# Transformer trunk layers with differential and forgetting attention, gating and RMS normalisation

A Trainium2 kernel in Tile, and a series of changes to it. Each change is traced through the code, then its result is given.

Each layer projects normalised activations, held as high and low parts in `acts`, into keys, queries, values and gates with TensorE matmuls that accumulate in PSUM. Attention runs over eight head pairs, where pairs 0 to 3 combine two softmax maps and pairs 4 to 7 add a cumulated forget bias loaded from `cscr` into `cb` tiles. Two Python generators, `attention` and `fills`, are interleaved by `layer` on the modelled clock `pe.t`, and keys in `box` tell attention which operands exist. The code order that results fixes the order in which tiles of one tag take their slots, and the build adds the waits between engines and DMAs. Head outputs go through `oscr` in DRAM to the output projection, which ends the layer.

## The inputs

The reference program's inputs, by name, type and shape:

~~~text
x: float32 [1, 1024, 1024]
meta_tokens: float32 [16, 1024]
norm_gain: float32 [2, 1024]
w_in: float32 [2, 1024, 4104]
forget_bias: float32 [2, 8]
lambda_q1: float32 [2, 64]
lambda_k1: float32 [2, 64]
lambda_q2: float32 [2, 64]
lambda_k2: float32 [2, 64]
subln_gain: float32 [2, 128]
w_out: float32 [2, 1024, 1024]
final_gain: float32 [1024]
~~~

## The kernel

This version passes the check below. Parts that the changes do not touch are left out, as marked.

~~~python
import math
from contextlib import ExitStack
import concourse.bass as bass
import concourse.tile as tile
from concourse import mybir
from concourse._compat import with_exitstack
F32 = mybir.dt.float32
F32R = mybir.dt.float32r
BF16 = mybir.dt.bfloat16
I32 = mybir.dt.int32
AF = mybir.ActivationFunctionType
ALU = mybir.AluOpType
P = 128
D = 1024
KT = D // P
N_META = 16
SEQ = 1024
T = N_META + SEQ
HD = 64
RMS_EPS = 1e-6
SUBLN_EPS = 1e-5
BIG = 1e30
SCALE = HD ** -0.5
BS = [0, 80, 208, 336, 464, 592, 720, 848, 976]
BE = BS[1:] + [T]
NB = 9
CS = [0, 336, 720]
CE = [336, 720, T]
CW = 384
WB, XB, QB, EB, AB, GB, OB, TCB = 8, 4, 8, 6, 2, 3, 3, 3
MW = 512
TB, SB = 2, 3
HIA = [1, 1, 0, 1, 1, 1, 1, 1, 0, 1, 1, 0]
LOP = [1, 1, 1, 1, 1, 1, 0, 0, 0, 1, 1, 0]
ORDER = ("k0 q0 k1 q1 | g0 k2 v1 q2 | g1 k3 q3 | g2 v2 k4 q4 | g3 k5 q5 | g4 v3 h k6 q6 | k7 q7 g5 | "
         "g6 g7")
START = "T0 S0 N0 x2 S1 T1 N1 v v v v v v S2 T2 N2 v v v v v v"
COL, TRAN, TURN = 0.458e-3, 0.109, 0.088
LS, LSC, LT, L1S, LROT, LFOX = ((1.9, 0.0033), (3.4, 0.0042)), 0.7, 2.4, 4.87, 8.0, 5.61
OT1, OT2, OT3, OW, OL = 2.46, 4.57, 2.54, 7.53, 4.52
CMAX, SLACK, RMIN, RMAX, STEP, FR0, FR1 = 3.17, 0.4, 0.03, 2.52, 2, 2, 2
COST = {"k": 11.4, "q": 11.4, "g": 11.4, "v": 25.7, "h": 0.0}
FADD = [0.0, 0.0, 0.0, 0.0, 0.0, 0.0, 0.0, 20.0]
ATT = [26.3] * 4 + [36.0] * 4
DQ, DK, DV, DG, FQ, FK, FV, FF, FG = 0, 512, 1024, 1536, 2048, 2560, 3072, 3584, 3592
C_ID, C_U, C_DM, C_DM0 = 0, 128, 256, 256 + T
C_END = C_DM0 + 80
SHUF = list(range(8, 16)) + list(range(8)) + list(range(16, 32))
def pieces(n):
    k = -(-n // 512)
    w = -(-n // k)
    w += w % 2
    out, a = [], 0
    while a < n:
        b = min(n, a + w)
        out.append((a, b))
        a = b
    return out
@with_exitstack
def trunk_kernel(ctx, tc, x, meta, norm_gain, w_in, fbias, lq1, lk1, lq2, lk2,
# ... lines 61 to 63 left out
    cp = ctx.enter_context(tc.tile_pool(name="cp", bufs=1))
    sb = ctx.enter_context(tc.tile_pool(name="sb", bufs=1))
    ps = ctx.enter_context(tc.tile_pool(name="ps", bufs=1, space=bass.MemoryType.PSUM))
    dr = ctx.enter_context(tc.tile_pool(name="dr", bufs=1, space=bass.MemoryType.DRAM))
    dma = nc.sync.dma_start
    ident = cp.tile([P, P], F32, name="ident")
    cb16 = cp.tile([P, 2 * P], BF16, name="cb16")
    identb, trib = cb16[:, 0:P], cb16[:, P:2 * P]
    dm = cp.tile([P, MW], BF16, name="dm")
    dm0 = cp.tile([P, 80], BF16, name="dm0")
    for t, r, a in ((dm, 64, MW - 64), (dm0, N_META, N_META)):
        nc.gpsimd.memset(t, 0.0)
        nc.gpsimd.memset(t[0:r, a:], BIG)
    ng = cp.tile([P, depth, KT], F32, name="ng")
    sg = cp.tile([P, depth], F32, name="sg")
    fb = cp.tile([P, depth, 8], F32, name="fb")
    ones = cp.tile([P, 1], F32, name="ones")
    nc.vector.memset(ones, 1.0)
    zero1 = cp.tile([P, 1], F32, name="zero1")
    nc.vector.memset(zero1, 0.0)
    neglam = cp.tile([P, depth], F32, name="neglam")
    sgs = [cp.tile([P, 1], F32, name=f"sgs{l}") for l in range(depth)]
    fgc = cp.tile([P, KT], F32, name="fgc")
    qls = [[cp.tile([P, CE[c] - CS[c]], F32R, name=f"ql{c}{s}") for s in range(2)]
           for c in range(3)]
    ats = [cp.tile([P, 2 * CW + 192], F32R, name=f"at{i}") for i in range(AB)]
    AH, AL = 128, CW + 192
    dma(out=ident, in_=cst[:, C_ID:C_ID + P])
    for t in ats:
        nc.gpsimd.memset(t[:, 0:AH].bitcast(F32), 0.0)
        nc.gpsimd.memset(t[:, AL - 64:AL].bitcast(F32), 0.0)
    for c in range(3):
        for s in range(2):
            nc.gpsimd.memset(qls[c][s][64 - 64 * s:128 - 64 * s, :].bitcast(F32), 0.0)
    nc.scalar.activation(zero1, zero1, AF.Copy)
    def st(tag, w, dt=F32, bufs=None):
        bufs = bufs or {"tc": TCB}.get(tag, 3)
        return sb.tile([P, w], dt, name=tag, tag=tag, bufs=bufs)
    def big(tag, bufs, dt=F32):
        return sb.tile([P, T], dt, name=tag, tag=tag, bufs=bufs)
# ... lines 104 to 123 left out
    hscr = dr.tile([KT, P, T], F32, name="hscr")
    oscr = dr.tile([depth, 3, KT, P, CW], F32, name="oscr")
    nscr = dr.tile([depth, 4, T], F32, name="nscr")
    cscr = dr.tile([depth, 8, T], F32, name="cscr")
# ... lines 128 to 131 left out
        def add(self, kind, t):
            self.t += t + TURN * (kind != self.kind)
            self.kind = kind
        def scored(self):
            self.evicted = self.evicted[1:] + [max(self.t, self.evicted[-1]) + LSC]
    pe = Clock()
    const = {}
    when = {}
    def mm(o, a, b, start, stop, passes=1):
        n = math.prod(b.shape[1:])
        nc.tensor.matmul(o, a, b, start=start, stop=stop)
        pe.add(b.dtype == BF16, max(n * passes * COL, 0.056))
    def tr(o, a, idn):
        nc.tensor.transpose(o, a, idn)
        pe.add(2, TRAN)
    def drive(steps):
        t0 = pe.t
        for _ in steps:
            if pe.t == t0:
                pe.t += 0.5
            t0 = pe.t
    def rsqrt_small(xs, n, rows):
        i = sb.tile([P, 36], I32, name="rsi", tag="rsi", bufs=1)
        y = sb.tile([P, 36], I32, name="rsy", tag="rsy", bufs=2)
        t = sb.tile([P, 36], F32, name="rst", tag="rst", bufs=1)
# ... lines 157 to 165 left out
    def proj_ps(tag="pj"):
        return ps.tile([P, 512], F32, name=tag, tag=tag, bufs={"pj": 2, "sc": SB, "tp": TB}[tag])
    def att_ps():
        return ps.tile([P, 512], F32, name="tp", tag="tp", bufs=TB)
    def bcast_rows(rs, c):
        pt = proj_ps()
        for b in range(3):
            j = 3 * c + b
            n = BE[j] - BS[j]
            o = BS[j] - CS[c]
            mm(pt[:, o:o + n], rs[:n, b:b + 1].to_broadcast([n, P]), ident[:n, :n], True, True, 4)
        return pt
# ... lines 178 to 192 left out
    def load_w(src, k, cols):
        n = sum(b - a for a, b in cols)
        kk = 2 if n == P else 1
        sg_ = sb.tile([P, kk, n], F32, name="wst", tag="wst", bufs=XB)
# ... lines 197 to 201 left out
        hi = sb.tile([P, kk, n], F32R, name="whi", tag="whi", bufs=WB)
        lo = sb.tile([P, kk, n], F32R, name="wlo", tag="wlo", bufs=WB)
# ... lines 204 to 211 left out
    def load_w_all(src, cols):
        out_, k = [], 0
        while k < KT:
            r = load_w(src, k, cols)
            out_ += r
            k += len(r)
        return out_
    def skip(l, c):
        return N_META if l == depth - 1 and c == 0 else 0
    def mtile(ws, act, c, box, o=0):
        w = CE[c] - CS[c]
        while act[c] is None:
            yield True
        hi, lo = act[c]
        pt = proj_ps()
        box.append(pt)
        n = 0
        for k in range(KT):
            wh, wl = ws[k]
            for a, b in ((wh, hi), (wl, hi), (wh, lo)):
                mm(pt[:, o:w], a, b[:, k, o:w], n == 0, n == 3 * KT - 1)
                n += 1
            if k % STEP == STEP - 1 and k < KT - 1:
                yield
    def hc_tiles():
        a = sb.tile([P, 9 * 256], F32, name="hc", tag="v", bufs=3)
        b = sb.tile([P, T], F32, name="hcb", tag="kt", bufs=4)
        return a, b
    def hc_view(hc, c, k):
        w = CE[c] - CS[c]
        a, b = hc
        return a[:, k * w:(k + 1) * w] if k < 6 else b[:, (k - 6) * w:(k - 5) * w]
    def hc_load(hc, c):
        w = CE[c] - CS[c]
        for t_, lo, hi in ((hc[0], 0, 6), (hc[1], 6, 8)):
            dma(out=t_[:, 0:(hi - lo) * w].rearrange("p (k w) -> p k w", w=w),
                in_=hscr[lo:hi, :, CS[c]:CE[c]].rearrange("k p w -> p k w"))
    def hc_store(hc, c):
        w = CE[c] - CS[c]
        for t_, lo, hi in ((hc[0], 0, 6), (hc[1], 6, 8)):
            dma(out=hscr[lo:hi, :, CS[c]:CE[c]].rearrange("k p w -> p k w"),
                in_=t_[:, 0:(hi - lo) * w].rearrange("p (k w) -> p k w", w=w))
    def act_tiles(c):
        w = CE[c] - CS[c]
        hi = sb.tile([P, KT, w], F32R, name=f"acth{c}", tag=f"acth{c}", bufs=1)
        lo = sb.tile([P, KT, w], F32R, name=f"actl{c}", tag=f"actl{c}", bufs=1)
        return hi, lo
    def make_hn(l, c, hc, rs):
        w = CE[c] - CS[c]
        pt = bcast_rows(rs, c)
        rb = st("tc", CW)
        nc.scalar.activation(rb[:, :w], pt[:, :w], AF.Copy)
        hi, lo = act_tiles(c)
        for k in range(KT):
            norm_piece(l, k, hc_view(hc, c, k), rb[:, :w], hi[:, k, :], lo[:, k, :])
        return hi, lo
# ... lines 268 to 295 left out
    def first_turn(c, xts):
# ... lines 297 to 299 left out
        for k in range(KT):
            pt = ps.tile([P, 512], F32, name="sc", tag="sc", bufs=SB)
# ... lines 302 to 314 left out
    def first_norm(c, hs, rs):
        w = CE[c] - CS[c]
        pt = bcast_rows(rs, c)
        rb = st("gs", CW, bufs=GB)
        nc.scalar.activation(rb[:, :w], pt[:, :w], AF.Copy)
        hi, lo = act_tiles(c)
        for k in range(KT):
            norm_piece(0, k, hs[k], rb[:, :w], hi[:, k, :], lo[:, k, :])
        return hi, lo
    def norm_piece(l, k, src, rb, hi, lo):
        t = st("tc", CW)
        w = src.shape[-1]
        nc.vector.scalar_tensor_tensor(t[:, :w], src, ng[:, l, k:k + 1], rb, ALU.mult, ALU.mult)
        nc.scalar.activation(hi, t[:, :w], AF.Copy)
        eng = nc.gpsimd if k % 2 else nc.vector
        eng.tensor_tensor(lo, t[:, :w], hi.bitcast(F32), ALU.subtract)
    def rotate(pt, c, scale, o=0):
        a, b = CS[c] + o, CE[c]
        w = b - a
        rt = sb.tile([P, T], F32, name="cb", tag="cb", bufs=2)[:, 0:2 * w]
# ... lines 335 to 345 left out
    def split(hi, lo, src, scale=1.0):
        nc.scalar.activation(hi, src, AF.Copy, scale=scale)
        if scale == 1.0:
            nc.vector.tensor_tensor(lo, src, hi.bitcast(F32), ALU.subtract)
        else:
            nc.vector.scalar_tensor_tensor(lo, src, scale, hi.bitcast(F32), ALU.mult, ALU.subtract)
    def halves(s):
        return slice(64 * s, 64 * s + 64), slice(64 - 64 * s, 128 - 64 * s)
# ... lines 354 to 372 left out
    def q_unit(l, p, acts, box):
# ... lines 374 to 376 left out
        for c in range(3):
# ... lines 378 to 388 left out
            for s in range(2):
                r, ro = halves(s)
                split(qq[s][r, o:w], ql[s][r, o:w], src[r, o:w], scale)
                nc.gpsimd.tensor_scalar(qq[s][ro, o:w], qq[s][r, o:w].bitcast(F32), 1.0, 1.0,
                                        ALU.mult, ALU.mult)
            box["q", p, c] = (qq, ql)
            when["q", p, c] = pe.t + (LROT if diff else LFOX)
            yield
    def v_unit(l, u, acts, box):
        diff = u < 2
        v0 = (DV if diff else FV) + (u % 2) * 256
        cols = [(v0, v0 + 256)]
        n = 256
        ff = u == 2
        if ff:
            cols.append((FF, FF + 8))
            n = 264
        while u and box.get("vp", 0) < 2 * u - 1:
            yield True
        ws = load_w_all(w_in[l], cols)
        vt = [sb.tile([P, NB, 256], F32R, name="v", tag="v", bufs=3) for _ in range(2)]
        if ff:
            z = st("ffz", NB * 8, bufs=1)
            nc.vector.memset(z, 0.0)
        for j in range(NB):
            c = j // 3
            while acts[c] is None:
                yield True
            hi, lo = acts[c]
            sz = BE[j] - BS[j]
            pad = 64 if j == NB - 1 else 0
            o = BS[j] - CS[c] - pad
            m = sz + pad
            pt = proj_ps()
            i = 0
            for k in range(KT):
                wh, wl = ws[k]
                for a, b in ((hi, wh), (hi, wl), (lo, wh)):
                    mm(pt[:m, :n], a[:, k, o:o + m], b[:, :n], i == 0, i == 3 * KT - 1)
                    i += 1
                if k == 3:
                    yield
            for s in range(2):
                src = pt[pad:m, s * P:(s + 1) * P]
                if pad:
                    nc.gpsimd.memset(vt[s][0:pad, j, :].bitcast(F32), 0.0)
                if diff:
                    vh, vl = vt[s][pad:m, j, 0:P], vt[s][pad:m, j, P:2 * P]
                else:
                    src = src.rearrange("p (h d) -> p h d", h=2)
                    vv = vt[s][pad:m, j, :].rearrange("p (h x d) -> p h x d", h=2, x=2)
                    vh, vl = vv[:, :, 0, :], vv[:, :, 1, :]
                split(vh, vl, src, 1.0 if diff else 0.5)
            if ff:
                nc.vector.tensor_tensor(z[:sz, j * 8:(j + 1) * 8], pt[pad:m, 256:264],
                                        fb[:sz, l, :], ALU.add)
            box["v", 2 * u, j], box["v", 2 * u + 1, j] = vt
            when["v", 2 * u, j] = when["v", 2 * u + 1, j] = pe.t + 2.0
            if ff and j == NB - 1:
                box["lf"] = log_forget(l, z)
            yield
    def log_forget(l, z):
        n = NB * 8
        az = st("tc", CW)[:, :n]
        nc.vector.scalar_tensor_tensor(az, z, -1.0, z, ALU.mult, ALU.max)
        e = st("tc", CW)[:, :n]
        nc.scalar.activation(e, az, AF.Exp, scale=-1.0)
        d = st("tc", CW)[:, :n]
        nc.vector.tensor_scalar(d, e, 2.0, None, ALU.add)
        nc.vector.reciprocal(d, d)
        s = az
        nc.vector.tensor_tensor(s, e, d, ALU.mult)
        w = d
        nc.vector.tensor_tensor(w, s, s, ALU.mult)
        q = e
        nc.vector.tensor_scalar(q, w, 1.0 / 15, None, ALU.mult)
        for i in (13, 11, 9, 7, 5, 3):
            nc.vector.scalar_tensor_tensor(q, q, 1.0 / i, w, ALU.add, ALU.mult)
        nc.vector.scalar_tensor_tensor(q, q, 1.0, s, ALU.add, ALU.mult)
        nc.vector.tensor_scalar(z, z, 0.0, None, ALU.min)
        nc.vector.scalar_tensor_tensor(z, q, -2.0, z, ALU.mult, ALU.add)
        def cumulate():
            crow = big("cb", 2)
            upper = st("tc", CW)
            dma(out=upper[:, 0:P], in_=cst[:, C_U:C_U + P])
            for c in range(3):
                pt = proj_ps("sc")
                for j in range(3 * c, 3 * c + 3):
                    sz = BE[j] - BS[j]
                    o = BS[j] - CS[c]
                    mm(pt[:8, o:o + sz], z[:sz, j * 8:(j + 1) * 8], upper[:sz, :sz], True, True, 4)
                for j in range(3 * c, 3 * c + 3):
                    o = BS[j] - CS[c]
                    sz = BE[j] - BS[j]
                    prev = crow[:8, BS[j] - 1:BS[j]] if j else zero1[:8, :]
                    nc.vector.tensor_scalar(crow[:8, BS[j]:BE[j]], pt[:8, o:o + sz], prev, None,
                                            ALU.add)
            dma(out=cscr[l], in_=crow[:8, :])
        return cumulate
    def gate(l, p, acts, box):
        g0 = (DG if p < 4 else FG) + (p % 4) * P
        ws = load_w_all(w_in[l], [(g0, g0 + P)])
        parts = 1 if p < 4 else 2
        def finished(p, c):
            return sum((p, c, s) in box["fin"] for s in range(parts))
        def load_o(p, c):
            n = finished(p, c)
            if not n:
                return ()
            w = CE[c] - CS[c]
            o = st("ta", CW, F32, OB)
            dma(out=o[0:n * P // parts, :w], in_=oscr[l, c, p, 0:n * P // parts, 0:w])
            return (o,) * n
        for c in range(3):
            w = CE[c] - CS[c]
            while box["kept"] >= (GB - 1 if p == 7 and c else GB):
                yield True
            mb, c0 = [], skip(l, c)
            yield from mtile(ws, acts, c, mb, c0)
            there = load_o(p, c)
            pt = mb[0]
            th = st("tc", CW)
            nc.scalar.activation(th[:, c0:w], pt[:, c0:w], AF.Tanh, scale=0.5)
            keep = len(there) < parts
            g = st("gs", CW, bufs=GB) if keep else th
            nc.vector.scalar_tensor_tensor(g[:, c0:w], th[:, c0:w], 1.0, pt[:, c0:w],
                                           ALU.add, ALU.mult)
            if there:
                o = there[0][0:len(there) * P // parts, c0:w]
                nc.gpsimd.tensor_tensor(o, o, g[0:o.shape[0], c0:w], ALU.mult)
                dma(out=oscr[l, c, p, 0:o.shape[0], c0:w], in_=o)
                box["done"]["g", c] = pe.t + 2.0
            if keep:
                box["kept"] += 1
                box["gs", p, c] = g
            yield
    def scores(kt, q, s, j, ext, bias, tri, l=None):
        pad = 64 if j == NB - 1 else 0
        sz = BE[j] - BS[j]
        m = sz + pad
        c = j // 3
        qq, ql = q
        q = slice(BS[j] - pad - CS[c], BE[j] - CS[c])
        rows = slice(0, m)
        e = big("e", EB)
        mn = st("mn", 4, bufs=6)
        pcs = pieces(ext)
        for i, (a, b) in enumerate(pcs):
            pt = ps.tile([P, 512], F32, name="sc", tag="sc", bufs=SB)
            b2 = max(b, 256) if len(pcs) == 1 else b
            mm(pt[:m, :b2 - a], qq[s][:, q], kt[s][:, a:b2], True, False)
            last = tri and i == len(pcs) - 1
            mm(pt[:m, :b2 - a], ql[s][:, q], kt[s][:, a:b2], False, not last)
            if last:
                mm(pt[:m, BS[j] - a:b - a], identb[:m, :m], trib[:m, pad:pad + sz], False, True)
            pe.scored()
            least = 3e38 if i == 0 else mn[rows, i - 1:i]
            if tri or i == len(pcs) - 1:
                nc.vector.tensor_tensor_reduce(
                    e[rows, a:b], pt[rows, :b - a], bias(a, b)[rows, :], op0=ALU.add, op1=ALU.min,
                    scale=1.0, scalar=least, accum_out=mn[rows, i:i + 1])
            else:
                nc.vector.tensor_scalar(e[rows, a:b], pt[rows, :b - a], 1.0, least, ALU.mult,
                                        ALU.min, accum_out=mn[rows, i:i + 1])
        if l is None:
            l = st("ls", 2, bufs=6)[:, 0:1]
        nc.scalar.activation(e[rows, :ext], e[rows, :ext], AF.Exp, scale=-1.0,
                             bias=mn[rows, len(pcs) - 1:len(pcs)], accum_out=l[rows, :])
        return e, l, rows
    class Unit:
        def __init__(self, l, p, s, c, box):
            self.l, self.p, self.s, self.c, self.box = l, p, s, c, box
            self.w = CE[c] - CS[c]
            self.at = {}
            self.tiles = (6, 8, 7) if c == 2 else range(3 * c, 3 * c + 3)
            self.nblk = 3 * c + 3
            self.diff = p < 4
            self.ev = {}
            self.ready = 0.0
            self.begun = False
        def score_steps(self):
            return [(j, m) for j in self.tiles for m in range(2 if self.diff else 1)]
        def score(self, j, m):
            l, ext = self.l, BE[j]
            if j == self.tiles[-1] and (m if self.diff else self.s):
                self.box["sc_ok"].add((self.p, self.c))
            kt = self.box["k", self.p, self.c]
            q = self.box["q", self.p, self.c]
            if not self.diff:
                cb = self.box["cb", self.s]
                e, l, rows = scores(kt, q, self.s, j, ext, lambda a, b: cb[:, a:b], True)
                r = st("rl", 2, bufs=6)
                nc.vector.reciprocal(r[rows, 0:1], l[rows, :])
                nc.gpsimd.tensor_scalar(e[rows, :ext], e[rows, :ext], r[rows, 0:1], 1.0,
                                        ALU.mult, ALU.mult)
                self.at[j] = e, rows
                self.ready = max(self.ready, pe.t + LS[0][0] + LS[0][1] * ext)
                return
            l0 = self.box["l0"][:, self.p, j:j + 1]
            def bias(a, b):
                return dm0[:, a:b] if j == 0 else dm[:, MW - ext + a:MW - ext + b]
            e, ls, rows = scores(kt, q, m, j, ext, bias, False, l0 if m == 0 else None)
            if m == 0:
                r = st("rl", 2, bufs=6)
                nc.gpsimd.tensor_scalar(r[rows, 0:1], l0[rows, :], neglam[rows, l:l + 1], 1.0,
                                        ALU.mult, ALU.mult)
                self.e0 = e, r
                return
            e0, r = self.e0
            nc.vector.reciprocal(r[rows, 1:2], ls[rows, :])
            nc.vector.tensor_tensor(r[rows, 1:2], r[rows, 1:2], r[rows, 0:1], ALU.mult)
            nc.vector.scalar_tensor_tensor(e0[rows, :ext], e[rows, :ext], r[rows, 1:2],
                                           e0[rows, :ext], ALU.mult, ALU.add)
            self.at[j] = e0, rows
            self.ready = max(self.ready, pe.t + LS[1][0] + LS[1][1] * ext)
        def pad(self, j):
            return 64 if j == NB - 1 else 0
        def groups(self):
            n = self.nblk
            return [(j,) for j in range(n - 2)] + [(n - 2, n - 1)]
        def transp(self, g):
            c, w = self.c, self.w
            tp = att_ps()
            n0 = BS[max(g[0], 3 * c)] - CS[c]
            kz = BE[g[0]] - BS[g[0]]
            for i in self.tiles:
                e, rows = self.at[i]
                o = BS[i] - CS[c] - self.pad(i)
                for j in g:
                    if i >= j:
                        oo = o if j == g[0] else w
                        k0 = BS[j] - self.pad(j)
                        tr(tp[:kz, oo:oo + BE[i] - CS[c] - o], e[rows, k0:k0 + kz],
                           ident[rows, rows])
            n1 = w if len(g) == 1 else w + BE[g[1]] - BS[g[1]] + self.pad(g[1])
            t = ats[self.box["at"] % AB]
            self.box["at"] += 1
            ah, al = (t[:kz, x:x + n1 - n0] for x in (AH, AL))
            nc.scalar.activation(ah, tp[:kz, n0:n1], AF.Copy)
            nc.vector.tensor_tensor(al, tp[:kz, n0:n1], ah.bitcast(F32), ALU.subtract)
            ready = pe.t + LT
            if c and g[0] < 3 * c or g[0] == 0:
                self.ev[g[0]] = (n0, ah, al, ready)
            else:
                z = max(256 - (w - n0), 0)
                self.ev[g[0]] = (n0 - z, *(t[:kz, x - z:x + w - n0] for x in (AH, AL)), ready)
            if len(g) == 2:
                two = []
                for x in (AH, AL):
# ... lines 638 to 641 left out
        def av(self, j):
            w = self.w
            kz = BE[j] - BS[j] + self.pad(j)
            if j == 0:
                self.po = ps.tile([P, 512], F32, name="po", tag="po", bufs=1)
            n1, ah, al, _ = self.ev.pop(j)
            v = self.box["v", self.p, j]
            if self.diff:
                vh, vl = v[:kz, j, 0:P], v[:kz, j, P:2 * P]
                prods = ((vh, ah), (vl, ah), (vh, al))
            else:
                vs = v[:kz, j, self.s * P:(self.s + 1) * P]
                prods = ((vs, ah), (vs, al))
            o = self.po[:, n1:w]
            if len(ah.shape) == 3:
                o = o.rearrange("p (x w) -> p x w", x=2)
            for n, (a, b) in enumerate(prods):
                mm(o, a, b, j == 0 and n == 0, j == self.nblk - 1 and n == len(prods) - 1)
        def finish(self):
            l, p, c, w, po = self.l, self.p, self.c, self.w, self.po
            g = self.box.get(("gs", p, c))
            o = st("ta", CW, F32, OB)
            late = []
            if self.diff:
                hr = slice(0, P)
                nc.scalar.activation(o[:, :w], po[:, :w], AF.Copy, scale=sgs[l][:, 0:1])
                sq = st("ta", CW, F32, OB)
                nc.scalar.activation(sq[:, :w], po[:, :w], AF.Square)
                late.append((pe.t + L1S, lambda: head_sums(sq, c, p, self.box)))
            else:
                hr = slice(64 * self.s, 64 * self.s + 64)
                lo = st("ta", CW, F32, OB)
                nc.scalar.activation(lo[0:64, :w], po[64:128, :w], AF.Copy)
                nc.vector.tensor_tensor(o[hr, :w], po[0:64, :w], lo[0:64, :w], ALU.add)
            if g is not None:
                c0 = skip(l, c)
                nc.gpsimd.tensor_tensor(o[hr, c0:w], o[hr, c0:w], g[hr, c0:w], ALU.mult)
            dma(out=oscr[l, c, p, hr, 0:w], in_=o[hr, :w])
            self.box["fin"].add((p, c, self.s))
            if self.diff or self.s:
                self.box["kept"] -= g is not None
                self.box["done"][p, c] = pe.t
            return late
    def head_sums(sq, c, p, box):
        box["sums"] += 1
        pt = proj_ps("sc")
        for b in range(3):
            j = 3 * c + b
            a = BE[j] - P - CS[c] if j == NB - 1 else BS[j] - CS[c]
            mm(pt[:, b:b + 1], sq[:, a:a + P], ones, True, True, 4)
        nc.vector.tensor_copy(box["ms"][:, p, 3 * c:3 * c + 3], pt[:, 0:3])
    def attention(l, box):
        units = [Unit(l, p, s, c, box) for p in range(8) for c in range(3)
                 for s in range(1 if p < 4 else 2)]
        def score(u, step):
            if not u.begun:
                u.begun = True
                if u.c == 0 and u.s == 0:
                    box["sp"] = u.p
                    for s in range(0 if u.diff else 2):
                        cb = box["cb", s] = big("cb", 2)
                        h = 2 * (u.p - 4) + s
                        dma(out=cb, in_=cscr[l, h:h + 1, :].to_broadcast([P, T]))
            u.score(*step)
        late = []
        todo = units[0].score_steps()
        yield 0.0, ("k", 0, 0)
        yield 0.0, ("q", 0, 0)
        while todo:
            yield pe.evicted[0], None
            score(units[0], todo.pop(0))
        for i, u in enumerate(units):
            nx = units[i + 1] if i + 1 < len(units) else None
            todo = nx.score_steps() if nx else []
            free = EB - 3
            if nx and nx.diff:
                free = 2 * free - 1
            if nx and nx.p != u.p and not nx.diff:
                free = 0
            gs = u.groups()
            n = len(gs)
            seq = [("t", g) for g in gs[:TB]]
            for i, g in enumerate(gs):
                seq += [("a", j) for j in g]
                if i + TB < n:
                    seq.append(("t", gs[i + TB]))
            nt = 0
            yield u.ready, ("v", u.p, 0)
            box["vp"] = u.p
            for k, (what, j) in enumerate(seq):
                if late and pe.t >= late[0][0]:
                    late.pop(0)[1]()
                    yield 0.0, None
                if what == "t":
                    u.transp(j)
                    nt += 1
                else:
                    yield u.ev[j][3], ("v", u.p, j)
                    u.av(j)
                yield 0.0, None
                if todo and (nt == n or (free > 0 and nt >= FR0 and k % FR1 == FR1 - 1)):
                    free -= 1
                    yield 0.0, ("k", nx.p, nx.c)
                    yield pe.evicted[0], ("q", nx.p, nx.c)
                    score(nx, todo.pop(0))
                    yield 0.0, None
            for t0, f in late:
                yield t0, None
                f()
            late = u.finish()
            while todo:
                yield 0.0, ("k", nx.p, nx.c)
                yield pe.evicted[0], ("q", nx.p, nx.c)
                score(nx, todo.pop(0))
                yield 0.0, None
        for t0, f in late:
            yield t0, None
            f()
    def head_norms(l, box):
        while box["sums"] < 12:
            yield True
        v, l0 = st("msv", 36, bufs=1), box["l0"].rearrange("p h j -> p (h j)")
        nc.vector.scalar_tensor_tensor(v, l0, SUBLN_EPS, l0, ALU.mult, ALU.mult)
        nc.vector.scalar_tensor_tensor(v, box["ms"].rearrange("p h j -> p (h j)"), 1.0 / P, v,
                                       ALU.mult, ALU.add)
        rs = rsqrt_small(v, 36, P)
        def turn():
            pt = proj_ps("sc")
            tr(pt[:36, 0:P], rs, ident)
            rt = st("tc", CW)[:, 0:P]
            nc.scalar.activation(rt[:36, :], pt[:36, 0:P], AF.Copy)
            for h in range(4):
                for j0, j1 in ((0, 1), (1, 8), (8, 9)):
                    n = BE[j0] - BS[j0]
                    dma(out=nscr[l, h, BS[j0]:BE[j1 - 1]].rearrange("(j t) -> j t", t=n),
                        in_=rt[9 * h + j0:9 * h + j1, P - n if j0 == NB - 1 else 0:
                               P if j0 == NB - 1 else n])
        box["lf"] = turn
    def out_load(l, c, t, k0):
        w = CE[c] - CS[c]
        dma(out=t[1].bitcast(F32)[:, k0:k0 + 4, :],
            in_=oscr[l, c, k0:k0 + 4, :, 0:w].rearrange("k p w -> p k w"))
    def out_split(l, c, t, k0):
        w = CE[c] - CS[c]
        hi, lo = t
        of = lo.bitcast(F32)
        for k in range(k0, k0 + 4):
            if k < 4:
                t2 = st("tc", CW)
                dma(out=t2[:, :w], in_=nscr[l, k:k + 1, CS[c]:CE[c]].to_broadcast([P, w]))
                nc.vector.tensor_tensor(t2[:, :w], of[:, k, :], t2[:, :w], ALU.mult)
                split(hi[:, k, :], lo[:, k, :], t2[:, :w])
            else:
                split(hi[:, k, :], lo[:, k, :], of[:, k, :])
    def out_main(l, c, hc, act, box):
        w = CE[c] - CS[c]
        ssq = st("gs", CW, bufs=GB)
        box.append([ssq])
        for n in range(KT):
# ... lines 801 to 807 left out
            if l < depth - 1:
                dma(out=hscr[n, :, CS[c]:CE[c]], in_=hv)
            last = l == depth - 1 and c == 2 and n == KT - 1
            if n == 0:
                nc.scalar.activation(ssq[:, :w], hv, AF.Square)
            else:
                sq = st("ta", CW, F32, OB) if last else st("tc", CW)
                nc.scalar.activation(sq[:, :w], hv, AF.Square)
                if last:
                    box[0].append(sq)
                else:
                    nc.gpsimd.tensor_tensor(ssq[:, :w], ssq[:, :w], sq[:, :w], ALU.add)
            if l == depth - 1:
                nc.scalar.activation(hv, hv, AF.Copy, scale=fgc[:, n:n + 1])
            yield
            if last:
                break
            if l == depth - 1 and c == 2 and n == 4:
                box.append(turn_ps(("sc", "sc", "sc")))
                turn_back(hc, c, range(4), box[1])
    def turn_ps(tags):
        return [ps.tile([P, 512], F32, name=t, tag=t, bufs={"sc": SB, "tp": TB, "po": 1}[t])
                for t in tags]
    def turn_back(hc, c, ks, pts):
        for j, pt in zip(range(3 * c, 3 * c + 3), pts):
            sz = BE[j] - BS[j]
            o = BS[j] - CS[c]
            for k in ks:
                tr(pt[:sz, k % 4 * P:(k % 4 + 1) * P], hc_view(hc, c, k)[:, o:o + sz], ident)
    def out_tail(l, c, hc, ob, new):
# ... lines 838 to 857 left out
        if c < 2:
            while pe.t < t0 + 3.0:
                yield
        for b in range(3):
            j = 3 * c + b
            sz = BE[j] - BS[j]
            o = BS[j] - CS[c]
            r0 = N_META if j == 0 else 0
            ot = big("e", EB)
            for half in range(2):
                if c == 2:
                    pt = (ob[1], two)[half][b]
                else:
                    pt = ps.tile([P, 512], F32, name="sc", tag="sc", bufs=SB)
# ... lines 872 to 880 left out
                if c == 2:
                    dma(out=out[0, BS[j] - N_META:BE[j] - N_META, cols], in_=ot[:sz, cols])
            if c < 2:
                dma(out=out[0, BS[j] + r0 - N_META:BE[j] - N_META, :], in_=ot[r0:sz, 0:D])
                t0 = pe.t
                while pe.t < t0 + OT3:
                    yield
    def weave(main, side):
        for _ in main:
            next(side, None)
            yield
    def fills(l, acts, box, new):
        unit = {"k": k_unit, "q": q_unit, "g": gate, "v": v_unit}
        todo = ORDER.replace("|", "").split()
        other = None
        while todo:
            u = todo.pop(0)
            now = head_norms(l, box) if u == "h" else unit[u[0]](l, int(u[1]), acts, box)
            for r in now:
                if r and other is None:
                    g = next((x for x in todo if x[0] == "g"), None)
                    if g and u[0] != "v":
                        todo.remove(g)
                        other = gate(l, int(g[1]), acts, box)
                if r and other is not None:
                    r = next(other, "end")
                    if r == "end":
                        other, r = None, True
                yield r
            if "lf" in box and u[0] not in "vh":
                box.pop("lf")()
            if other is not None and (not todo or todo[0][0] == "v"):
                yield from other
                other = None
        ts, hcs = [], []
        for c in range(3):
            hcs.append(hc_tiles())
            hc_load(hcs[c], c)
            ts.append(act_tiles(c))
            out_load(l, c, ts[c], 0)
            t0 = pe.t
            while pe.t < t0 + OL and (7, 2) not in box["done"]:
                yield True
            out_split(l, c, ts[c], 0)
            if c == 1:
                break
        tail = iter(())
        for c in range(3):
            while (7, c) not in box["done"]:
                yield True
            out_load(l, c, ts[c], 4)
            out_split(l, c, ts[c], 4)
            t0 = max(box["done"][7, c], box["done"].get(("g", c), 0.0))
            while pe.t < t0 + OW and (7, 2) not in box["done"]:
                yield True
            ob = []
            yield from weave(out_main(l, c, hcs[c], ts[c], ob), tail)
# ... lines 938 to 946 left out
    def layer(l, acts, box, new):
        for n in ("ms", "l0"):
            box[n] = sb.tile([P, 4, NB], F32, name=n, tag=n, bufs=1)
# ... lines 950 to 952 left out
        fdone = adone = 0.0
        fcost = [sum(COST[u[0]] for u in part.split()) + x for part, x in zip(ORDER.split("|"), FADD)]
        for need, key in attention(l, box):
            adone += pe.t - t0
            p = box.get("sp", 0)
            left = sum(fcost[:p + 1]) - fdone, sum(ATT[:p + 1]) - adone
            ratio = min(max(left[0] / max(left[1], 1.0), RMIN), RMAX)
            credit += ratio * (pe.t - t0)
            while key is not None and key not in box:
                t1 = pe.t
                assert next(fill, "end") is None, key
                credit -= pe.t - t1
                fdone += pe.t - t1
            need = max(need, when.get(key, 0.0))
            credit = max(credit, -CMAX)
            while credit > 0 or pe.t < need - SLACK:
# ... lines 969 to 1010 left out
_INS = ["x", "meta_tokens", "norm_gain", "w_in", "forget_bias", "lambda_q1", "lambda_k1",
# ... lines 1012 to 1036 left out
def kernel(**inputs):
# ... lines 1038 to 1046 left out
    for name, a in host.items():
        arrays[f"in_{name}_dram"] = a
        args.append(nc.dram_tensor(f"in_{name}_dram", a.shape, _mybir.dt.from_np(a.dtype),
                                   kind="ExternalInput").ap())
    args.append(nc.dram_tensor("out_0_dram", (1, SEQ, D), _mybir.dt.float32,
# ... lines 1052 to 1057 left out
~~~

## The check

Each version is built for the chip and then run in the instruction-level simulator with its race detector on. The run must end, and the outputs must be finite and agree with the reference within bounds. A version can fail by a data race (a PSUM bank conflict among them), a semaphore race, a deadlock, NaN or inf, wrong values, a read of memory that it has not written, or a refusal by the build. The simulator fills memory that was never written with NaN and refuses most reads of bytes that still belong to an earlier tile. Tile gives a tile its slot at its first write; tiles of one tag take their slots in the order in which the code first writes them, while other ready work may be reordered; a deadlock over slots is found when the kernel is built.

## Change 1, to the kernel above

~~~diff
--- before.py
+++ after.py
@@ -32,12 +32,13 @@
 TB, SB = 2, 3
 HIA = [1, 1, 0, 1, 1, 1, 1, 1, 0, 1, 1, 0]
 LOP = [1, 1, 1, 1, 1, 1, 0, 0, 0, 1, 1, 0]
-ORDER = ("k0 q0 k1 q1 | g0 k2 v1 q2 | g1 k3 q3 | g2 v2 k4 q4 | g3 k5 q5 | g4 v3 h k6 q6 | k7 q7 g5 | "
-         "g6 g7")
+ORDER = ("k0 q0 k1 q1 | k2 q2 v1 g0 | k3 q3 g1 | k4 v2 q4 g2 | k5 q5 g3 | k6 q6 v3 h g4 | "
+         "k7 q7 g5 | g6 g7")
 START = "T0 S0 N0 x2 S1 T1 N1 v v v v v v S2 T2 N2 v v v v v v"
 COL, TRAN, TURN = 0.458e-3, 0.109, 0.088
 LS, LSC, LT, L1S, LROT, LFOX = ((1.9, 0.0033), (3.4, 0.0042)), 0.7, 2.4, 4.87, 8.0, 5.61
 OT1, OT2, OT3, OW, OL = 2.46, 4.57, 2.54, 7.53, 4.52
+LLF, LCUM = 8.0, 8.0
 CMAX, SLACK, RMIN, RMAX, STEP, FR0, FR1 = 3.17, 0.4, 0.03, 2.52, 2, 2, 2
 COST = {"k": 11.4, "q": 11.4, "g": 11.4, "v": 25.7, "h": 0.0}
 FADD = [0.0, 0.0, 0.0, 0.0, 0.0, 0.0, 0.0, 20.0]
@@ -445,9 +446,9 @@
             box["v", 2 * u, j], box["v", 2 * u + 1, j] = vt
             when["v", 2 * u, j] = when["v", 2 * u + 1, j] = pe.t + 2.0
             if ff and j == NB - 1:
-                box["lf"] = log_forget(l, z)
+                box["lf"] = log_forget(l, z, box)
             yield
-    def log_forget(l, z):
+    def log_forget(l, z, box):
         n = NB * 8
         az = st("tc", CW)[:, :n]
         nc.vector.scalar_tensor_tensor(az, z, -1.0, z, ALU.mult, ALU.max)
@@ -484,6 +485,8 @@
                     nc.vector.tensor_scalar(crow[:8, BS[j]:BE[j]], pt[:8, o:o + sz], prev, None,
                                             ALU.add)
             dma(out=cscr[l], in_=crow[:8, :])
+            box["cum"] = True
+            when["cum"] = pe.t + LCUM
         return cumulate
     def gate(l, p, acts, box):
         g0 = (DG if p < 4 else FG) + (p % 4) * P
@@ -703,6 +706,9 @@
                         h = 2 * (u.p - 4) + s
                         dma(out=cb, in_=cscr[l, h:h + 1, :].to_broadcast([P, T]))
             u.score(*step)
+        def there(u):
+            return all(x in box and when.get(x, 0.0) <= pe.t + SLACK
+                       for x in (("k", u.p, u.c), ("q", u.p, u.c), "cum")[:2 if u.diff else 3])
         late = []
         todo = units[0].score_steps()
         yield 0.0, ("k", 0, 0)
@@ -725,7 +731,7 @@
                 seq += [("a", j) for j in g]
                 if i + TB < n:
                     seq.append(("t", gs[i + TB]))
-            nt = 0
+            nt = due = 0
             yield u.ready, ("v", u.p, 0)
             box["vp"] = u.p
             for k, (what, j) in enumerate(seq):
@@ -739,10 +745,11 @@
                     yield u.ev[j][3], ("v", u.p, j)
                     u.av(j)
                 yield 0.0, None
-                if todo and (nt == n or (free > 0 and nt >= FR0 and k % FR1 == FR1 - 1)):
+                due += nt >= FR0 and k % FR1 == FR1 - 1
+                if todo and (nt == n or (free > 0 and due > 0)) and there(nx):
                     free -= 1
-                    yield 0.0, ("k", nx.p, nx.c)
-                    yield pe.evicted[0], ("q", nx.p, nx.c)
+                    due -= 1
+                    yield pe.evicted[0], None
                     score(nx, todo.pop(0))
                     yield 0.0, None
             for t0, f in late:
@@ -751,6 +758,8 @@
             late = u.finish()
             while todo:
                 yield 0.0, ("k", nx.p, nx.c)
+                if not nx.diff:
+                    yield 0.0, "cum"
                 yield pe.evicted[0], ("q", nx.p, nx.c)
                 score(nx, todo.pop(0))
                 yield 0.0, None
@@ -906,9 +915,11 @@
                     r = next(other, "end")
                     if r == "end":
                         other, r = None, True
+                if "lf" in box and pe.t > box["lft"]:
+                    box.pop("lf")()
                 yield r
-            if "lf" in box and u[0] not in "vh":
-                box.pop("lf")()
+            if u[0] in "vh":
+                box["lft"] = pe.t + LLF
             if other is not None and (not todo or todo[0][0] == "v"):
                 yield from other
                 other = None
~~~

The change reorders `ORDER`, scores ahead only when `there` finds its operands ready, and times the `lf` callbacks by `lft`, with a `cum` key for `cumulate`. Two things are to be checked: whether `box["lft"]` is set whenever the loop in `fills` reads it, and whether `cumulate` writes `cscr` before any `cb` load is issued, without `fills` running out first.

`lf` first enters `box` at the last block of `v2`, and `fills` reads `box["lft"]` only behind `"lf" in box`. The end of `v1`, earlier in `ORDER`, has set `lft` to `pe.t + LLF`. Since then `v2` alone has issued 9 × 24 = 216 matmuls of 264 columns, 26.1 on the clock against 8.0, so `cumulate` runs in that same step, before `q4` begins. `head_norms` sets `lf` as it ends, and the line after its loop renews `lft`. `k7` and `q7` still follow `h`, at 11.4 each by `COST` against 8.0, so `turn` runs before `out_split` reads `nscr`.

`cumulate` issues `dma(out=cscr[l], in_=crow[:8, :])` and then sets `box["cum"]`. A forgetting unit reaches `score` in two ways: `there` tests three keys for it, and the closing loop yields `"cum"`, on which `layer` advances `fills`; pair 3 has set `vp` to 3 by then, so `v2` does not stall there. Every `cb` load thus stands behind the store in the code and waits for it. `crow` returns its slot after the store, so the two loads find both `cb` slots.

Verdict: it passes the check.

Result: the version passed the check.

## Change 2, to the kernel above

~~~diff
--- before.py
+++ after.py
@@ -32,8 +32,8 @@
 TB, SB = 2, 3
 HIA = [1, 1, 0, 1, 1, 1, 1, 1, 0, 1, 1, 0]
 LOP = [1, 1, 1, 1, 1, 1, 0, 0, 0, 1, 1, 0]
-ORDER = ("k0 q0 k1 q1 | g0 k2 v1 q2 | g1 k3 q3 | g2 v2 k4 q4 | g3 k5 q5 | g4 v3 h k6 q6 | k7 q7 g5 | "
-         "g6 g7")
+ORDER = ("k0 q0 k1 q1 | k2 q2 v1 g0 | k3 q3 g1 | k4 v2 q4 g2 | k5 q5 g3 | k6 q6 v3 h g4 | "
+         "k7 q7 g5 | g6 g7")
 START = "T0 S0 N0 x2 S1 T1 N1 v v v v v v S2 T2 N2 v v v v v v"
 COL, TRAN, TURN = 0.458e-3, 0.109, 0.088
 LS, LSC, LT, L1S, LROT, LFOX = ((1.9, 0.0033), (3.4, 0.0042)), 0.7, 2.4, 4.87, 8.0, 5.61
@@ -703,6 +703,9 @@
                         h = 2 * (u.p - 4) + s
                         dma(out=cb, in_=cscr[l, h:h + 1, :].to_broadcast([P, T]))
             u.score(*step)
+        def there(u):
+            return all(x in box and when.get(x, 0.0) <= pe.t + SLACK
+                       for x in (("k", u.p, u.c), ("q", u.p, u.c)))
         late = []
         todo = units[0].score_steps()
         yield 0.0, ("k", 0, 0)
@@ -725,7 +728,7 @@
                 seq += [("a", j) for j in g]
                 if i + TB < n:
                     seq.append(("t", gs[i + TB]))
-            nt = 0
+            nt = due = 0
             yield u.ready, ("v", u.p, 0)
             box["vp"] = u.p
             for k, (what, j) in enumerate(seq):
@@ -739,10 +742,11 @@
                     yield u.ev[j][3], ("v", u.p, j)
                     u.av(j)
                 yield 0.0, None
-                if todo and (nt == n or (free > 0 and nt >= FR0 and k % FR1 == FR1 - 1)):
+                due += nt >= FR0 and k % FR1 == FR1 - 1
+                if todo and (nt == n or (free > 0 and due > 0)) and there(nx):
                     free -= 1
-                    yield 0.0, ("k", nx.p, nx.c)
-                    yield pe.evicted[0], ("q", nx.p, nx.c)
+                    due -= 1
+                    yield pe.evicted[0], None
                     score(nx, todo.pop(0))
                     yield 0.0, None
             for t0, f in late:
~~~

The change reorders `ORDER` and lets attention score ahead only when `there` finds the next unit's `k` and `q` ready, carrying missed turns in `due`. Two things are to be checked: whether `cumulate`, called from `fills` after a later unit, writes `cscr` before the first `cb` load reads it, and whether every step left in `todo` is scored before its unit's `transp`.

`ORDER` now has `k4 v2 q4`. `v2` leaves `cumulate` in `box["lf"]`, and `u[0] not in "vh"` delays the call until `q4` has ended. `("q", 4, 0)` enters `box` after the first of `q4`'s three column ranges, and `there` accepts it 5.61 - 0.4 = 5.21 later; the other two ranges, 704 of 1040 columns, take 7.7 of the 11.4. Attention begins the first forgetting unit in between and takes both `cb` slots for its loads from `cscr[l]`.

`cumulate` comes after that. It fills three `sc` tiles, all of `SB`, and the `tensor_scalar` that empties them writes `crow`, a third `cb` tile. Both `cb` tiles stay held until the pair's units with `c` = 2 are scored. Every further score needs an `sc` tile, and the `sc` tiles wait for `crow`. That closes the circle. The loads also read `cscr[l]` unwritten, but the slots fail first, at the build.

The closing `while todo` loop scores what is left before the next unit's `transp`, so that place holds.

Verdict: it deadlocks.

Result: the version deadlocked.

~~~text
DeadlockException: Deadlock detected!
Tile ms_10660 (needed by I-10661, InstMemset from kernel.py::954) is waiting for a slot of tag 'ms' (without tag= or offset=, a tile's tag is its name) of pool 'sb' (bufs=1); all of that tag's slots are held by ms_815.
Tile rsv_10380 (needed by I-10381, InstMemset from kernel.py::187) is waiting for a slot of tag 'rsv' (without tag= or offset=, a tile's tag is its name) of pool 'sb' (bufs=2); all of that tag's slots are held by rsv_9344, rsv_9847.
Tile whi_5386 (needed by I-5388, InstActivation from kernel.py::206) is waiting for a slot of tag 'whi' (without tag= or offset=, a tile's tag is its name) of pool 'sb' (bufs=8); all of that tag's slots are held by whi_4792, whi_4798, whi_4804, whi_4810, whi_5074, whi_5080, whi_5086, whi_5092.
[cut]
~~~

## Change 3, on top of change 1

~~~diff
--- before.py
+++ after.py
@@ -708,7 +708,7 @@
             u.score(*step)
         def there(u):
             return all(x in box and when.get(x, 0.0) <= pe.t + SLACK
-                       for x in (("k", u.p, u.c), ("q", u.p, u.c), "cum")[:2 if u.diff else 3])
+                       for x in (("k", u.p, u.c), ("q", u.p, u.c)))
         late = []
         todo = units[0].score_steps()
         yield 0.0, ("k", 0, 0)
~~~

The change drops `cum` from the keys that `there` tests, so scoring ahead waits on `k` and `q` alone. Two things are to be checked: whether `cumulate` has written `cscr` in code order by the time `q` of the first forgetting head is in `box`, and whether the `crow` and `cb` tiles can share the two `cb` slots in the resulting order.

`ORDER` has `k4 v2 q4`, and `fills` takes these units one after another. In its last block `v2` stores the callback in `box["lf"]` and yields. At that yield `fills` compares `pe.t` with `box["lft"]`, which dates from the end of `v1` plus 8.0. Since then `v2` alone has issued 9 × 24 = 216 matmuls of 264 columns, 216 × 264 × 0.458e-3 = 26.1. The comparison is true, so `cumulate` issues `dma(out=cscr[l], in_=crow[:8, :])` before `q4` has begun. `("q", 4, 0)` in `box` therefore implies the store, and each load waits for the store whose bytes it reads.

Of `crow` and the first pair's two load tiles, `crow` is written first under the tag `cb`, which has two slots. Its columns come from `z`, `upper` and three `sc` tiles, and its last reader is the store; none of these needs a `cb` load. The slot of `crow` is returned, and the two loads take the two slots with no tile ahead of them that waits on them.

Verdict: it passes the check.

Result: the version passed the check.

## Change 4, on top of change 1

This one passes the check and is taken as given; later changes start from it.

~~~diff
--- before.py
+++ after.py
@@ -915,11 +915,9 @@
                     r = next(other, "end")
                     if r == "end":
                         other, r = None, True
-                if "lf" in box and pe.t > box["lft"]:
-                    box.pop("lf")()
                 yield r
-            if u[0] in "vh":
-                box["lft"] = pe.t + LLF
+            if "lf" in box and u[0] not in "vh":
+                box.pop("lf")()
             if other is not None and (not todo or todo[0][0] == "v"):
                 yield from other
                 other = None
~~~

## Change 5, on top of change 4

~~~diff
--- before.py
+++ after.py
@@ -38,7 +38,6 @@
 COL, TRAN, TURN = 0.458e-3, 0.109, 0.088
 LS, LSC, LT, L1S, LROT, LFOX = ((1.9, 0.0033), (3.4, 0.0042)), 0.7, 2.4, 4.87, 8.0, 5.61
 OT1, OT2, OT3, OW, OL = 2.46, 4.57, 2.54, 7.53, 4.52
-LLF, LCUM = 8.0, 8.0
 CMAX, SLACK, RMIN, RMAX, STEP, FR0, FR1 = 3.17, 0.4, 0.03, 2.52, 2, 2, 2
 COST = {"k": 11.4, "q": 11.4, "g": 11.4, "v": 25.7, "h": 0.0}
 FADD = [0.0, 0.0, 0.0, 0.0, 0.0, 0.0, 0.0, 20.0]
@@ -446,9 +445,9 @@
             box["v", 2 * u, j], box["v", 2 * u + 1, j] = vt
             when["v", 2 * u, j] = when["v", 2 * u + 1, j] = pe.t + 2.0
             if ff and j == NB - 1:
-                box["lf"] = log_forget(l, z, box)
+                box["lf"] = log_forget(l, z)
             yield
-    def log_forget(l, z, box):
+    def log_forget(l, z):
         n = NB * 8
         az = st("tc", CW)[:, :n]
         nc.vector.scalar_tensor_tensor(az, z, -1.0, z, ALU.mult, ALU.max)
@@ -485,8 +484,6 @@
                     nc.vector.tensor_scalar(crow[:8, BS[j]:BE[j]], pt[:8, o:o + sz], prev, None,
                                             ALU.add)
             dma(out=cscr[l], in_=crow[:8, :])
-            box["cum"] = True
-            when["cum"] = pe.t + LCUM
         return cumulate
     def gate(l, p, acts, box):
         g0 = (DG if p < 4 else FG) + (p % 4) * P
@@ -758,8 +755,6 @@
             late = u.finish()
             while todo:
                 yield 0.0, ("k", nx.p, nx.c)
-                if not nx.diff:
-                    yield 0.0, "cum"
                 yield pe.evicted[0], ("q", nx.p, nx.c)
                 score(nx, todo.pop(0))
                 yield 0.0, None
~~~

The change removes the `cum` entries, the `LLF` and `LCUM` constants and the wait on `cum` in the closing `while todo` loop, leaving `there` as it was. Two things are to be checked: whether `cumulate` writes `cscr` before that loop's first `cb` load is issued, and whether `there`, which still names `cum`, leaves every forgetting unit's steps to be scored elsewhere.

`cumulate` is called in `fills` after `q4` has ended. The closing loop now asks for two keys only, and `("q", 4, 0)` enters `box` after the first of `q4`'s three column ranges. `layer` then needs `pe.t` at `when` less `SLACK`, 5.61 - 0.4 = 5.21 later, while the other two ranges, 704 of 1040 columns, take 7.7 of the 11.4. Attention, waiting in that loop, scores the first step of p = 4 with `q4` unfinished and takes both `cb` slots for loads from `cscr[l]`.

`cumulate` follows. It fills three `sc` tiles, all of `SB`; the `tensor_scalar` that empties them writes `crow`, a third `cb` tile. `crow` waits for a `cb` slot, the two slots wait for the scores of `c` = 2, those scores wait for an `sc` tile, and all three `sc` tiles wait for `crow`. The loads also read `cscr[l]` unwritten; the build stops first.

No line sets `cum` now, so `there` refuses every forgetting unit and the closing loop scores it, which alone is harmless.

Verdict: it deadlocks.

Result: the version deadlocked.

~~~text
DeadlockException: Deadlock detected!
Tile ms_10656 (needed by I-10657, InstMemset from kernel.py::954) is waiting for a slot of tag 'ms' (without tag= or offset=, a tile's tag is its name) of pool 'sb' (bufs=1); all of that tag's slots are held by ms_815.
Tile rsv_10376 (needed by I-10377, InstMemset from kernel.py::187) is waiting for a slot of tag 'rsv' (without tag= or offset=, a tile's tag is its name) of pool 'sb' (bufs=2); all of that tag's slots are held by rsv_9281, rsv_9843.
Tile whi_5255 (needed by I-5257, InstActivation from kernel.py::206) is waiting for a slot of tag 'whi' (without tag= or offset=, a tile's tag is its name) of pool 'sb' (bufs=8); all of that tag's slots are held by whi_4785, whi_4791, whi_4797, whi_4803, whi_5050, whi_5056, whi_5062, whi_5068.
[cut]
~~~
